# Transformer block with RWKV, attention and a routed 32-expert MLP

A Trainium2 kernel in Tile, and a series of changes to it. Each change is traced through the code, then its result is given.

The kernel projects 256 tokens through an RWKV branch and an attention branch, merges them, and routes each token to 4 of 32 experts. The expert loop handles 64 token places per expert: `gather` picks tokens by a one-hot matmul, `ffn_up` and `ffn_down` run the MLP, and `combine` adds gated results into `y`. Weights stream on the SP queue through a ring of 19 heap slots, and `load_next` refills slots in the order of `wseq`. `arrange` moves one overfull expert into column `TWO` so that its second block runs while its weights are present, and `further` handles any remaining blocks under `tc.If`. Tile generates all waits; the tags "we", "wz", "pm", "pf" and "pa" bound how many temporary tiles live at once.

## The inputs

The reference program's inputs, by name, type and shape:

~~~text
x: float32 [1, 256, 1024]
c: float32 [1, 1024]
ctx: float32 [1, 256, 1024]
c_ctx: float32 [1024]
w_ada: float32 [1, 1024, 6144]
b_ada: float32 [1, 6144]
g_pre_mix: float32 [1, 1024]
g_post_mix: float32 [1, 1024]
g_pre_ffn: float32 [1, 1024]
g_post_ffn: float32 [1, 1024]
w_in: float32 [1, 1024, 4736]
b_in: float32 [1, 4736]
mu_prev: float32 [1, 1920]
mu_next: float32 [1, 1920]
att_sinks: float32 [1, 8]
w0_f: float32 [1, 512]
w0_b: float32 [1, 512]
w2_f: float32 [1, 64, 512]
w2_b: float32 [1, 64, 512]
a0_f: float32 [1, 512]
a0_b: float32 [1, 512]
a2_f: float32 [1, 64, 512]
a2_b: float32 [1, 64, 512]
g2: float32 [1, 128, 512]
k_k: float32 [1, 512]
k_a: float32 [1, 512]
r_k: float32 [1, 8, 64]
ln_x_w: float32 [1, 512]
ln_x_b: float32 [1, 512]
w_up_att: float32 [1, 512, 1024]
w_up_rwkv: float32 [1, 512, 1024]
w_out: float32 [1, 1024, 1024]
w_router: float32 [1, 1024, 32]
b_router: float32 [1, 32]
w_gate_up: float32 [1, 32, 1024, 2048]
b_gate_up: float32 [1, 32, 2048]
w_down: float32 [1, 32, 1024, 1024]
b_down: float32 [1, 32, 1024]
~~~

## The kernel

This version passes the check below. Parts that the changes do not touch are left out, as marked.

~~~python
import math
from contextlib import ExitStack
import concourse.bass as bass
import concourse.tile as tile
from concourse import mybir
from concourse._compat import with_exitstack
F32 = mybir.dt.float32
F32R = mybir.dt.float32r
I32 = mybir.dt.int32
AF = mybir.ActivationFunctionType
ALU = mybir.AluOpType
PSUM = bass.MemoryType.PSUM
AX = mybir.AxisListType
D = 1024
T = 256
NE = 32
HD = 64
ATT_SCALE = HD ** -0.5
GN_EPS = 64e-5
RMS_EPS = 1e-6
LIMIT = 7.0
ALPHA = 1.702
EH = math.exp(-0.5)
SLOT = 64
TWO = 12
VAT = 14
FREE = 4
K0, WL, AL, V0, KA, VA, R0, GL, Q0, G0 = 0, 4, 5, 6, 10, 11, 12, 16, 17, 21
NT_IN = 37
ENG = ("PE", "DVE", "Activation", "Pool")
FILL = dict(k0=2.91, k1=2.86, k=1.75, f0=5.3, f1=5.0, i0=0.7, j=0.5, j1=2.88, c1=2.0, c2=2.04, c3=2.4, d1=1.5, d2=2.58, c4=2.1, g=4.49)
_PC = {}
def _layout():
    o = 0
    for name, n in (("c", 16), ("bada", 16), ("gpre", 8), ("rb", 17), ("mup", 17), ("mun", 17),
                    ("qb", 4), ("kb", 2), ("w0", 8), ("a0", 8), ("kk", 4), ("ka", 4), ("rk", 4),
                    ("lnw", 4), ("lnb", 4), ("gb", 16)):
        _PC[name] = (o, n)
        o += n
    return o
NPC = _layout()
CO = {}
def _clayout():
    o = 0
    for name, n in (("bones", 128), ("cen", 128), ("rot", 128), ("cos", 256), ("sin", 256),
                    ("am0", 128), ("am1", 128), ("sm0", 128), ("sm1", 128), ("scan", 256), ("hb", 128)):
        CO[name] = (o, n)
        o += n
    o = 2048
    for name, n in (("ident", 128), ("one", 2), ("sel", 2), ("tri", 128)):
        CO[name] = (o, n)
        o += n
    return o
NCO = _clayout()
@with_exitstack
def kernel_body(ctx: ExitStack, tc: tile.TileContext, A, out, dbg=None, stop=None):
    nc = tc.nc
    PE, V, S, G = nc.tensor, nc.vector, nc.scalar, nc.gpsimd
    dma = nc.sync.dma_start
    def mm(o, lhsT, rhs, start=True, stop=True):
        PE.matmul(o, lhsT, rhs, start=start, stop=stop)
    def show(name, ap):
        if dbg is not None and name in dbg:
            dma(dbg[name], ap)
    psum = ctx.enter_context(tc.tile_pool(name="psum", bufs=1, space=PSUM))
    heap = ctx.enter_context(tc.tile_pool(name="heap", bufs=1))
    work = ctx.enter_context(tc.tile_pool(name="work", bufs=1))
    keep = ctx.enter_context(tc.tile_pool(name="keep", bufs=1))
    dram = ctx.enter_context(tc.tile_pool(name="dram", bufs=1, space=bass.MemoryType.DRAM))
    banks = {"pm": 4, "pf": 2, "pa": 2}
    works = {"wz": 4, "we": 5}
    def view(t, shape, p0=0):
        n = 1
        for d in shape[1:]:
            n *= d
        v = t[p0:p0 + shape[0], 0:n]
        if len(shape) == 3:
            v = v.rearrange("p (a b) -> p a b", b=shape[2])
        elif len(shape) == 4:
            v = v.rearrange("p (a b c) -> p a b c", b=shape[2], c=shape[3])
        return v
    def bank(tag, shape=(128, 512)):
        return view(psum.tile([128, 512], F32, tag=tag, name=tag, bufs=banks[tag]), shape)
    def U(slot, name, shape=(128, 2048)):
        return view(heap.tile([128, 2048], F32, tag="u" + slot, name=name), shape)
    def W(tag, name, shape):
        return view(work.tile([128, 520], F32, tag=tag, name=name, bufs=works[tag]), shape)
    def small(name, n, bufs=2):
        return work.tile([128, n], F32, tag=name, name=name, bufs=bufs)
    def split_hi(eng, hi, src):
        if eng is S:
            S.activation(hi.bitcast(F32R), src, AF.Copy)
        else:
            eng.tensor_copy(hi.bitcast(F32R), src)
    def split_lo(eng, lo, src, hi):
        eng.tensor_tensor(lo.bitcast(F32R), src, hi, op=ALU.subtract)
    def mm3(o, lhsT, rhs, start=True, stop=True):
        (ah, al_), (bh, bl) = ([t.bitcast(F32R) for t in q] for q in (lhsT, rhs))
        mm(o, ah, bl, start, False)
        mm(o, ah, bh, False, False)
        mm(o, al_, bh, False, stop)
    cst2 = keep.tile([128, 132], F32, name="cst2")
    pc = keep.tile([128, NPC], F32, name="pc")
    dma(pc, A["pcol"])
    dma(cst2, A["cst"][:, 2048:2180])
    xin = []
# ... lines 107 to 119 left out
    def C(name, a=0, b=None):
        o, n = CO[name]
        t = cst
        if o >= 2048:
            t, o = cst2, o - 2048
        return t[:, o + a:o + (n if b is None else b)]
    def P(name, i=0, n=None):
        o, m = _PC[name]
        return pc[:, o + i:o + i + (1 if n is None else n)]
    ident = C("ident")
    silu = keep.tile([128, 8, 2], F32, name="silu")
    cT = keep.tile([128, 8, 32], F32, name="cT")
# ... lines 132 to 136 left out
    V.tensor_tensor(cT[:, :, 0:2], silu, cv, op=ALU.mult)
    def rms_scale(src, slot):
        junk = U(slot, "junk", (128, D))
        ss = small("ss", 2, 4)[:, 0:1]
        S.activation(junk, src, AF.Square, accum_out=ss)
        V.tensor_scalar(ss, ss, 1.0 / D, RMS_EPS, op0=ALU.mult, op1=ALU.add)
        S.activation(ss, ss, AF.Sqrt)
        V.reciprocal(ss, ss)
        return ss
    def mean_scale(ss):
        V.tensor_tensor(ss[:, 0:1], ss[:, 0:1], ss[:, 1:2], op=ALU.add)
        V.tensor_scalar(ss[:, 0:1], ss[:, 0:1], 1.0 / D, RMS_EPS, op0=ALU.mult, op1=ALU.add)
        S.activation(ss[:, 0:1], ss[:, 0:1], AF.Sqrt)
        V.reciprocal(ss[:, 0:1], ss[:, 0:1])
# ... lines 151 to 160 left out
    def transposes(ks):
        for k in ks:
            tp = bank("pm", (128, 4, 128))
            for i in range(4):
                PE.transpose(tp[:, i, :], xin[i][:, k * 128:(k + 1) * 128], ident)
            tpv = tp.rearrange("p (r a) b -> p r (a b)", r=2)
            for r in (1, 0):
                if k % 2:
                    S.activation(hraw[r][:, k], tpv[:, r], AF.Copy)
                else:
                    V.tensor_copy(hraw[r][:, k], tpv[:, r])
    mod = keep.tile([128, 2, 8, 2], F32, name="mod")
# ... lines 173 to 202 left out
    def prep(ti):
        if ti in win or ti >= NT_IN:
            return
        n = len(win)
        raw = raws[min(n // 2, 2)][:, n % 2]
        dma(raw, A["win"][ti])
        slot = ("w0", "w1", "a6", "a2", "q0", "a5", "x1")[n] if n < 7 else ("w0", "w1")[(n - 7) % 2]
        t = U(slot, "win", (128, 2, 1024))
        split_hi(S, t[:, 0], raw)
        split_lo((G, G, V, V, G, V)[n] if n < 6 else (G, V)[n % 2], t[:, 1], raw, t[:, 0])
        win[ti] = [t[:, q].rearrange("p (k c) -> p k c", c=128) for q in range(2)]
    def proj(ti, n, ps, ks):
        prep(ti)
        for k in ks:
            for r in range(n // 256):
                mm3(ps[:, r * 256:r * 256 + 256], [w[:, k] for w in win[ti]], [h[:, k] for h in hT[r]],
                    k == 0 and r == 0, k == 7 and r == n // 256 - 1)
        if 7 in ks:
            for t in range(ti + 1, ti + 4):
                if ti > 5:
                    prep(t)
    streams = []
    debt = [0.0]
    def fill(us):
        debt[0] = max(debt[0], 0.0) + us if debt[0] > 0 else debt[0] + us
        while debt[0] > 0 and streams:
            try:
                debt[0] -= next(streams[0])
            except StopIteration:
                streams.pop(0)
    def proj_g(ti, n, out, tag="pf"):
        ps = bank(tag, (128, n))
        step = 1024 // n
        for k in range(0, 8, step):
            proj(ti, n, ps, range(k, k + step))
            yield 1.35
        out.append(ps)
# ... lines 240 to 259 left out
    dpc = keep.tile([128, 66], F32, name="dpc")
# ... lines 261 to 271 left out
    hgb = keep.tile([128, 16], F32, name="hgb")
    V.tensor_scalar(hgb, P("gb", 0, 16), 0.5, None, op0=ALU.mult)
    sinks = keep.tile([128, 8], F32, name="sinks")
    dma(sinks, A["sinks"].partition_broadcast(128))
    def shifted_g(ti, n, dst):
        o = []
        yield from proj_g(ti, n, o)
        shifted(ti, n, dst, o[0])
# ... lines 280 to 291 left out
    dr_mod = dram.tile([4, 1024], F32, name="drmod")
# ... lines 293 to 327 left out
    def ada_first():
        for k in range(8):
            yield from ada_tile(0, k, ("b0", "b1", "j0", "j1", "x0", "s1")[k % 6])
    def mix(a, b):
        todo = [a, b]
        while todo:
            for g in list(todo):
                try:
                    yield next(g)
                except StopIteration:
                    todo.remove(g)
    def chain_of(*gs):
        for g in gs:
            yield from g
# ... lines 342 to 372 left out
    LCP = keep.tile([128, 4, 2, 8], F32, name="LCP")
    LCl = keep.tile([64, 2, 8, 8], F32, name="LCl")
# ... lines 375 to 377 left out
    dr_ch = dram.tile([2, 4, 128, 4, 448], F32, name="drch")
    dr_m = [dram.tile([2, 64, 8, 4, 64], F32, name=f"dm{s}") for s in range(2)]
    nfeat = [0]
    late = []
    def chunks(t):
        return t.rearrange("p (c t) -> p c t", t=64)
    def feat(s, j, d):
# ... lines 385 to 403 left out
        E = W("we", "E", (128, 520))
# ... lines 405 to 473 left out
    def rope(raw, dst):
        ps = bank("pf", (128, 256))
        mm(ps, C("rot"), raw)
        t = W("wz", "rt", (128, 256))
        V.tensor_tensor(t, ps, C("sin"), op=ALU.mult)
        G.tensor_tensor(dst, raw, C("cos"), op=ALU.mult)
        V.tensor_tensor(dst, dst, t, op=ALU.add)
# ... lines 481 to 508 left out
    def last_state(s):
        a, b = (5 * s, 5 + 3 * s)
        for par in range(2):
            G.tensor_copy(LCl[:, :, par:8:2, a:b].rearrange("p d j c -> p j d c"),
                          LCP[par * 64:par * 64 + 64, :, :, a:b])
    def gate_low():
        yield from shifted_g(GL, 256, gl)
        S.activation(gl, gl, AF.Tanh, scale=0.5)
        V.tensor_scalar(gl, gl, 0.5, 0.5, op0=ALU.mult, op1=ALU.add)
    gates = [[(kf, nkk)[i // 4][:, i % 4, 256 - 256 * b:512 - 256 * b] for i in range(8)] for b in range(2)]
    def gate(b, i):
        o = []
        yield from proj_g(G0 + 8 * b + i, 256, o)
        sg = gates[b][i]
        S.activation(sg, o[0], AF.Tanh, bias=hgb[:, 8 * b + i:8 * b + i + 1], scale=0.5)
        G.tensor_scalar(sg, sg, 0.5, 0.5, op0=ALU.mult, op1=ALU.add)
# ... lines 525 to 572 left out
    dr_x = [dram.tile([2, 128, 32, 32], F32, name=f"dx{s}") for s in range(2)]
    def join(s, t1, t2):
# ... lines 575 to 587 left out
        Z = [W("we", "Z", (128, 16, 32)) for _ in range(2)]
# ... lines 589 to 606 left out
        yield Tt
    rows = [slice(0, 64), slice(64, 128)]
    seen = set()
    def chain_step(s, i, fac, xu, Tt, nxt, first, last):
        cb0 = 4 - 4 * s
        cs = (i, 3 - i)
        x0 = [xu[0:64, :, c, :] for c in cs]
        if first:
            for d in range(2):
                G.memset(x0[d], 0.0)
        groups = (slice(0, 4), slice(4, 8))
        p1s = W("we", "p1s", (128, 8, 64))
        for g, hs in enumerate(groups):
            p1 = bank("pm", (128, 4, 64))
            for q in range(4):
                for d in range(2):
                    mm(p1[rows[d], q, :], fac(d, 4 * g + q)[0], xu[:, 4 * g + q, cs[d], :])
            if g == 0 and not first:
                V.tensor_copy(p1s[:, hs], p1)
            else:
                S.activation(p1s[:, hs], p1, AF.Copy)
        ex = [None, None]
        if not first and not last:
            for d in range(2):
                ex[d] = W("we", "ex", (64, 8, 64))
                G.tensor_tensor(ex[d], x0[d], LCl[:, d, :, 4 * s + i].unsqueeze(2).to_broadcast([64, 8, 64]),
                                op=ALU.mult)
        if s == 1:
            xs = W("we", "xs", (128, 2, 4, 64))
            for d in range(2):
                for par in range(2):
                    G.tensor_copy(xs[rows[par], d], xu[0:64, par:8:2, cs[d], :])
        fill(FILL["d1" if s else "c1"])
        for g, hs in enumerate(groups):
            u = bank("pm", (128, 4, 64))
            for q in range(4):
                for d in range(2):
                    h = 4 * g + q
                    mm(u[rows[d], q, :], Tt[rows[d], h * 4 + cs[d], :], p1s[rows[d], h, :])
            if first:
                S.activation(x0[0][:, hs], u[rows[0]], AF.Copy)
            else:
                V.tensor_copy(x0[0][:, hs], u[rows[0]])
            S.activation(x0[1][:, hs], u[rows[1]], AF.Copy)
        fill(FILL["d2" if s else "c2"])
        def states(g):
            xn = bank("pm", (128, 4, 64))
            for q in range(4):
                for d in range(2):
                    mm(xn[rows[d], q, :], fac(d, 4 * g + q)[1], xu[:, 4 * g + q, cs[d], :])
            return xn
        def write(g, xn):
            tile_n, cols_n = nxt
            for d in range(2):
                dst = tile_n[0:64, groups[g], cols_n[d], :]
                if ex[d] is not None:
                    V.tensor_tensor(dst, xn[rows[d]], ex[d][:, groups[g]], op=ALU.add)
                elif d == 0:
                    V.tensor_copy(dst, xn[rows[d]])
                else:
                    S.activation(dst, xn[rows[d]], AF.Copy)
        def sums(g):
            for d in range(2):
                for h in range(4 * g, 4 * g + 4):
                    j, par = divmod(h, 2)
                    pr = rows[par]
                    _, _, rside, r = fac(d, h)
                    mm(yp[pr, d, j, :], xs[pr, d, j, :], r, True, False)
                    mm(yp[pr, d, j, :], xu[:, h, cs[d], :], rside, False, True)
        xn = [None if last else states(g) for g in range(2)]
        if not last and (s == 0 or i != 1):
            for g in range(2):
                write(g, xn[g])
        if s == 1:
            yp = bank("pm", (128, 2, 4, 64))
            for g in range(2):
                sums(g)
                if i == 1:
                    write(g, xn[g])
            for d in range(2):
                c = cs[d]
                yv = yT[:, :, c * 64:c * 64 + 64]
                if c in seen:
                    V.tensor_tensor(yv, yp[:, d], yv, op=ALU.add)
                else:
                    seen.add(c)
                    V.tensor_copy(yv, yp[:, d])
        fill(FILL["c3"] if s == 0 else FILL["c4"])
    streams.append(att_keys())
    streams += [shifted_g(R0 + j, 256, rf[:, j]) for j in range(4)]
    feats(0, FILL["f0"], lambda i: list(ada_tile(1, i, "x1")))
    fill(1000.0)
    debt[0] = 0.0
    last_state(0)
    inv0 = inverse(0, U("h2", "Mu"), U("h3", "Xi"))
    streams += [gate_low(), att_queries()] + [gate(0, i) for i in range(8)]
    feats(1, FILL["f1"], lambda i: next(inv0, None) if i < 2 else None)
    last_state(1)
    bonv, ggate = ksum, rf
    def gate_rwkv():
        for j in range(4):
            ps = bank("pm", (128, 256))
            mm(ps, lora[:, 2, j * 128:(j + 1) * 128], gl)
            S.activation(ggate[:, j], ps, AF.Copy, scale=P("lnw", j))
            V.scalar_tensor_tensor(bonv[:, j], bonv[:, j], P("lnb", j), ps, op0=ALU.add, op1=ALU.mult)
    def parts(t, *ns):
        o = 0
        for n in ns:
            yield t[:, o:o + n]
            o += n
    attT = U("a6", "attT", (128, 2, 4, T))
    def attention():
        def scores(u):
            qt, j = divmod(u, 4)
            mc = slice(128, 256) if qt == 0 else slice(0, 128)
            qs = slice(qt * 128, qt * 128 + 128)
# ... lines 723 to 727 left out
            for g in range(2):
                ps = bank("pa")
                mm(ps, qT[rows[g], j, qs], kT[rows[g]])
                V.tensor_tensor(ps[:, mc], ps[:, mc], C(f"am{qt}"), op=ALU.add)
                V.tensor_reduce(nmx[:, g:g + 1], ps, AX.X, ALU.max)
                V.tensor_scalar(nmx[:, g:g + 1], nmx[:, g:g + 1], sk[:, g:g + 1], -1.0, op0=ALU.max, op1=ALU.mult)
                S.activation(pt[:, g], ps, AF.Exp, bias=nmx[:, g:g + 1], accum_out=rsum[:, g:g + 1])
            V.tensor_tensor(es, sk, nmx, op=ALU.add)
# ... lines 736 to 741 left out
        def turn(pb):
            pt, pT = view(pb[:, 0:1024], (128, 2, 512)), view(pb[:, 1024:2048], (128, 2, 4, 128))
            for g in range(2):
                ps = bank("pa", (128, 4, 128))
                for kc in range(4):
                    PE.transpose(ps[:, kc, :], pt[:, g, kc * 128:(kc + 1) * 128], ident)
                S.activation(pT[:, g], ps, AF.Copy)
        def values(u, pb):
            qt, j = divmod(u, 4)
            pT = view(pb[:, 1024:2048], (128, 2, 4, 128))
            ps = bank("pa", (128, 128))
            for kc in range(4):
                for g in range(2):
                    mm(ps[rows[g]], vt[:, kc, rows[g]], pT[:, g, kc], kc == 0, kc == 3)
            ts = slice(qt * 128, qt * 128 + 128)
            split_hi(S, attT[:, 0, j, ts], ps)
            split_lo(V, attT[:, 1, j, ts], ps, attT[:, 0, j, ts])
# ... lines 759 to 781 left out
    def fac0(i):
        return lambda d, h: (sc0[d][:, h, (i, 3 - i)[d], :], bkt0[d][:, h, (i, 3 - i)[d], :], None, None)
# ... lines 784 to 788 left out
    def prep_up(slot):
        i = len(wu)
        raw = raws[2][:, i % 2]
        dma(raw, A["wup"][:, i])
        t = U(slot, "wu", (128, 2, 1024))
        split_hi(S, t[:, 0], raw)
        split_lo((G, V)[i % 2], t[:, 1], raw, t[:, 0])
        wu.append((t[:, 0], t[:, 1]))
    mg = U("a1", "merged", (128, 8, 256))
    def up(b, t, src):
        ps = bank("pf", (128, 256))
        for k in range(4):
            mm3(ps, [w[:, t * 128:(t + 1) * 128] for w in wu[4 * b + k]], [src[:, q, k] for q in range(2)],
                k == 0, k == 3)
        if b == 0:
            V.tensor_tensor(gates[0][t], ps, gates[0][t], op=ALU.mult)
        else:
            V.tensor_tensor(mg[:, t], ps, gates[1][t], op=ALU.mult)
            G.tensor_tensor(mg[:, t], mg[:, t], gates[0][t], op=ALU.add)
    def up_att():
        for t in range(8):
            up(0, t, attT)
            yield 1.35
    def prep_ups():
        for slot in ("w0", "w1", "h0", "h1", "s0", "s1", "h2", "a2"):
            prep_up(slot)
        yield 0.0
    mcol = mod.rearrange("p a k r -> p (a k r)")[:, 0:24].rearrange("p (a k) -> p a k", k=8)
    x2t = U("q0", "x2", (128, 2, D))
    x2 = [x2t[:, i] for i in range(2)]
    def lines(src, k0, w, ps, first, last):
        tp = bank("pa", (128, 4, 128))
        for k in range(4):
            PE.transpose(tp[:, k], src[:, k * 128:(k + 1) * 128], ident)
        t = W("wz", "lT", (128, 4, 128))
        S.activation(t, tp, AF.Copy)
        yield 0.9
        for k in range(4):
            mm(ps, t[:, k], w[:, k0 + k], first and k == 0, last and k == 3)
        yield 0.4
# ... lines 829 to 858 left out
    def fac1(ct):
        def f(d, h):
            j, par = divmod(h, 2)
            t = ct[d]
            return (t[:, j, par * 128:par * 128 + 64], t[:, j, 256 + par * 64:320 + par * 64],
                    t[:, j, par * 128 + 64:par * 128 + 128], t[rows[par], j, 384:448])
        return f
    yr = []
    def group_norm(c0, step):
        def part(t):
            return t.rearrange("p j (c t) -> p j c t", t=64)[:, :, c0:c0 + step + 1:step]
# ... lines 870 to 891 left out
        V.tensor_tensor(cen, cen, part(bonv), op=ALU.add)
        if not yr:
            yr.append(U("x0", "yr", (128, 2, 4, T)))
        split_hi(S, part(yr[0][:, 0]), cen)
        split_lo(V, part(yr[0][:, 1]), cen, part(yr[0][:, 0]))
        yield 0.9
    for i in range(4):
        ct = []
        for d in range(2):
            t = U((("x1", "j1"), ("b0", "b1"))[i % 2][d], "ct", (128, 4, 448))
            dma(t, dr_ch[d, (i, 3 - i)[d]])
            ct.append(t)
        chain_step(1, i, fac1(ct), xu1, Tt1, (xu1, (i + 1, 2 - i)), False, i == 3)
        if i == 2:
            streams[0] = mix(streams[0], group_norm(1, 1))
# ... lines 907 to 919 left out
    dr_x2 = dram.tile([T, D], F32, name="drx2")
# ... lines 921 to 924 left out
    rt = keep.tile([128, 2, 3, NE], F32, name="rt")
    posm, mask, gate = rt[:, :, 0], rt[:, :, 1], rt[:, :, 2]
    lg = small("lg", 2 * NE, 1).rearrange("p (i e) -> p i e", i=2)
    ss, Lm, mc = {}, {}, {}
    def outp(i, h, *others):
# ... lines 930 to 936 left out
        if h == 0:
            ss[i] = small("ss", 2, 4)
            Lm[i] = bank("pf", (128, NE))
        S.activation(W("wz", "mj", (128, 512)), mx, AF.Square, accum_out=ss[i][:, h:h + 1])
        mc[i, h] = W("we", "mc", (128, 512))
        S.activation(mc[i, h], mx, AF.Copy)
        V.tensor_tensor(m1[i][:, hs], mx, Gm[:, hs], op=ALU.mult)
    def logits(i, h):
        yield
        yield from lines(mc[i, h], 4 * h, wrG, Lm[i], h == 0, h == 1)
    def norms(i):
        s2 = small("ss", 2, 4)
        for h in range(2):
            hs = slice(h * 512, h * 512 + 512)
            V.scalar_tensor_tensor(x2[i][:, hs], m1[i][:, hs], ss[i][:, 0:1], x2[i][:, hs], op0=ALU.mult, op1=ALU.add)
            S.activation(W("wz", "mj", (128, 512)), x2[i][:, hs], AF.Square, accum_out=s2[:, h:h + 1])
            (G, V)[h].tensor_tensor(hf[i][:, hs], x2[i][:, hs], Af[:, hs], op=ALU.mult)
        l = lg[:, i]
        V.scalar_tensor_tensor(l, Lm[i], ss[i][:, 0:1], Lx[:, i], op0=ALU.mult, op1=ALU.add)
        mean_scale(s2)
        return s2
    def finish(i, s2, h):
        hs = slice(h * 512, h * 512 + 512)
        t = hf[i][:, hs]
        if h == 0:
            S.activation(t, t, AF.Copy, scale=s2[:, 0:1])
            G.tensor_tensor(t, t, Sf[:, hs], op=ALU.add)
        else:
            V.scalar_tensor_tensor(t, t, s2[:, 0:1], Sf[:, hs], op0=ALU.mult, op1=ALU.add)
    def top4(i, s2):
        l = lg[:, i]
        V.scalar_tensor_tensor(l, l, s2[:, 0:1], brr, op0=ALU.mult, op1=ALU.add)
        m8 = small("m8", 8)
        V.max(m8, l)
        V.tensor_copy(m4[i][:, 0:4], m8[:, 0:4])
        r = small("rep", NE)
        V.match_replace(r, m4[i], l, -3.0e38)
        V.tensor_tensor(mask[:, i], r, l, op=ALU.not_equal)
        V.tensor_scalar(l, l, m8[:, 0:1], None, op0=ALU.subtract)
    def places(i):
        ps = bank("pm", (128, NE))
        if i == 1:
            mm(ps, ones, mask[:, 0], True, False)
        mm(ps, tri, mask[:, i], i == 0, True)
        V.scalar_tensor_tensor(posm[:, i], ps, 1.0, mask[:, i], op0=ALU.add, op1=ALU.mult)
    wring = ["b0", "b1", "x1", "j1", "j0", "c", "a2", "t0", "h2", "x0", "a3", "a4", "w0", "w1", "h0", "h1", "a1", "q0",
             "h3"]
    nw = [0]
    wtiles = {}
    wfree = list(wring)
    rows = {}
    wslot = {}
    def load_weights(e, t, slot, start, row):
        w = U(slot, "wx", (128, 2, 1024) if t >= 8 else (128, 2048))
        src = A["wgu"][row, t] if t < 8 else A["wdn"][row, t - 8]
        if not isinstance(row, int):
            src = src.rearrange("o p c -> (o p) c" if t < 8 else "o p a c -> (o p) a c")
        start(w, src)
        wtiles[e, t] = w
        wslot[e, t] = slot
    wseq = [(e - t // 8, t) for e in range(NE + 1) for t in range(12) if (e > 0 or t < 8) and (e < NE or t >= 8)]
    def load_next(n=NE):
        for e, t in wseq[nw[0]:nw[0] + min(n, len(wfree))]:
            load_weights(e, t, wfree.pop(0), dma, rows[e] if e in rows else e)
            nw[0] += 1
    def used(e, ts):
        wfree.extend(wslot[e, t] for t in ts)
    def select(e, n):
        oh = W("we", "oh", (128, 2, n * SLOT))
        for i in range(2):
            V.tensor_tensor(oh[:, i].rearrange("p (n s) -> p n s", s=SLOT), iota.unsqueeze(1).to_broadcast([128, n, SLOT]),
                            posm[:, i, e:e + n].unsqueeze(2).to_broadcast([128, n, SLOT]), op=ALU.is_equal)
        return oh
    region.close()
    region.enter_context(tc.manual_schedule(engines={getattr(mybir.EngineType, n) for n in ENG}))
    m4 = [small("m4", 8) for _ in range(2)]
    for i in range(2):
        G.memset(m4[i], -3.0e38)
    iota = keep.tile([128, SLOT], F32, name="iota")
    G.iota(iota, pattern=[[1, SLOT]], base=1, channel_multiplier=0, allow_small_or_imprecise_dtypes=True)
    ones = W("we", "ones", (128, 128))
    G.memset(ones, 1.0)
    outp(0, 0)
    outp(0, 1, logits(0, 0))
# ... lines 1021 to 1028 left out
    g = logits(1, 1)
    next(g)
    mean_scale(ss[1])
    for _ in g:
        pass
    s2 = norms(1)
    top4(1, s2)
    finish(1, s2, 0)
    finish(1, s2, 1)
    places(0)
    places(1)
    oh = select(0, 4)
    dma(dr_x2.rearrange("(i p) d -> p i d", p=128), x2t)
    show("hf", hft)
    region.close()
    gs = small("gs", 2, 1)
    S.activation(lg, lg, AF.Exp)
    V.tensor_tensor(lg, lg, mask, op=ALU.mult)
    V.tensor_reduce(gs, lg, AX.X, ALU.add)
    V.reciprocal(gs, gs)
    V.tensor_tensor(gate, lg, gs.unsqueeze(2).to_broadcast([128, 2, NE]), op=ALU.mult)
    ps = bank("pm", (128, NE))
    for i in range(2):
        mm(ps, ones, mask[:, i], i == 0, i == 1)
    vend, vfirst, voff, idf = (pc[:, a * NE:a * NE + NE] for a in range(4))
    more = keep.tile([128, NE], F32, name="more")
    V.tensor_scalar(more, ps, float(SLOT), None, op0=ALU.is_gt)
    for b in (2, 3):
        V.scalar_tensor_tensor(more, ps, float(b * SLOT), more, op0=ALU.is_gt, op1=ALU.add)
    G.iota(idf, pattern=[[1, NE]], base=0, channel_multiplier=0, allow_small_or_imprecise_dtypes=True)
    show("rt", rt)
    if stop == "router":
        return
    load_next()
    bgu = W("we", "bgu", (128, 2, NE, 8))
    dma(bgu, A["bgu"])
    scr = U("s0", "scr", (128, 4, 512))
    y = U("a5", "y", (128, 2, D))
    G.memset(y, 0.0)
    def add_biases():
        bdn = [W("we", "bdn", (32, 512)) for _ in range(2)]
        for h in range(2):
            G.dma_start(bdn[h], A["bdn"][:, h * 512:(h + 1) * 512])
        for i in range(2):
            ps = bank("pf", (32, 128))
            PE.transpose(ps, gate[:, i], ident)
            gT = W("wz", "gT", (32, 128))
            V.tensor_copy(gT, ps)
            for h in range(2):
                ps = bank("pa")
                mm(ps, gT, bdn[h])
                V.tensor_tensor(y[:, i, h * 512:(h + 1) * 512], ps, y[:, i, h * 512:(h + 1) * 512], op=ALU.add)
    def gather(oh, dst):
        w = oh.shape[2]
        per = 512 // w
        for k0 in range(0, 8, per):
            n = min(per, 8 - k0)
            ps = bank("pa", (128, n, w))
            for k in range(n):
                for i in range(2):
                    mm(ps[:, k, :], hf[i][:, (k0 + k) * 128:(k0 + k + 1) * 128], oh[:, i], i == 0, i == 1)
            S.activation(dst[:, k0:k0 + n], ps, AF.Copy)
    def ffn_up(e, xT, dst, bias):
        gu = [bank("pm"), bank("pm")]
        for k in range(8):
            for m in range(2):
                for h in range(2):
                    c = m * 1024 + h * 512
                    mm(gu[m][h * 64:h * 64 + 64], xT[:, k], wtiles[e, k][:, c:c + 512], k == 0, k == 7)
        gus = [W("wz", f"gus{m}", (128, 512)) for m in range(2)]
        S.activation(gus[0], gu[0], AF.Copy)
        V.tensor_copy(gus[1], gu[1])
        f = []
        for m in range(2):
            ps = bank("pf", (128, 4, 128))
            for b in range(4):
                PE.transpose(ps[:, b, :], gus[m][:, b * 128:(b + 1) * 128], ident)
            t = W("wz", f"f{m}", (128, 8, 64))
            V.tensor_tensor(t, ps.rearrange("p b (h s) -> p (b h) s", h=2),
                            bias[:, m].unsqueeze(2).to_broadcast([128, 8, 64]), op=ALU.add)
            f.append(t)
        g, u = f
        V.tensor_scalar(g, g, LIMIT, None, op0=ALU.min)
        V.tensor_scalar(u, u, LIMIT, -LIMIT, op0=ALU.min, op1=ALU.max)
        sg = W("wz", "sgm", (128, 8, 64))
        S.activation(sg, g, AF.Tanh, scale=0.5 * ALPHA)
        V.scalar_tensor_tensor(sg, sg, 1.0, g, op0=ALU.add, op1=ALU.mult)
        V.scalar_tensor_tensor(dst.rearrange("p (k s) -> p k s", s=64), u, 1.0, sg, op0=ALU.add, op1=ALU.mult)
    def ffn_down(e, hT, yt, par, both=False):
        hT = hT.rearrange("p (b h s) -> p b h s", h=2, s=64)
        dn = bank("pa")
        for k in range(8):
            hh, b = divmod(k, 4)
            for n in range(2):
                ro = (n ^ par) * 64
                mm(dn[ro:ro + 64], hT[:, b, hh], wtiles[e, 8 + k // 2][:, k % 2, n * 512:(n + 1) * 512], k == 0, k == 7)
        pr = slice(par * 64, par * 64 + 64)
        for n in range(2):
            ro = (n ^ par) * 64
            if n == 1 and both:
                V.tensor_scalar(yt[n][pr], dn[ro:ro + 64], 0.5, None, op0=ALU.mult)
            else:
                S.activation(yt[n][pr], dn[ro:ro + 64], AF.Copy, scale=0.5)
    def token_gates(og, rows):
        ps = bank("pf", (128, 2, 128))
        for i in range(2):
            PE.transpose(ps[0:rows, i], og[:, i], ident)
        gt = W("wz", "gt", (128, 2, 128))
        S.activation(gt[0:rows], ps[0:rows], AF.Copy)
        return gt[0:rows]
    def pair_gates(e):
        og = W("we", "og", (128, 2, 2 * SLOT))
        for i in range(2):
            for n in range(2):
                V.tensor_scalar(og[:, i, n * SLOT:(n + 1) * SLOT], iota, posm[:, i, e + n:e + n + 1],
                                gate[:, i, e + n:e + n + 1], op0=ALU.is_equal, op1=ALU.mult)
        return token_gates(og, 128)
    def combine(gt, yt):
        for i in range(2):
            for n in range(2):
                ps = bank("pa")
                mm(ps, gt[:, i], yt[n])
                V.tensor_tensor(y[:, i, n * 512:(n + 1) * 512], ps, y[:, i, n * 512:(n + 1) * 512], op=ALU.add)
    spb = hgb
    spo = cT.rearrange("p k r -> p (k r)").rearrange("p (q i s) -> p q i s", q=2, s=SLOT)
    NV = T * 4 // SLOT - 1
    place = pc[:, 4 * NE:4 * NE + 2]
    kept = []
    ids = keep.tile([1, NE], I32, name="ids")
    nv = keep.tile([1, 1], I32, name="nv")
    def arrange():
        q = W("wz", "aq", (128, 512))
        hot, rest, s = (q[:, a * NE:a * NE + NE] for a in range(3))
        col = q[:, 128:192]
        one = q[:, 192:192 + NE]
        sw = W("wz", "sw", (128, 512))
        G.memset(one, 1.0)
        V.tensor_scalar(s, more, 0.0, None, op0=ALU.is_gt)
        G.memset(hot, 0.0)
        V.tensor_tensor_scan(hot[:, FREE:NE], one[:, FREE:NE], s[:, FREE:NE], 0.0, ALU.mult, ALU.add)
        V.scalar_tensor_tensor(hot[:, FREE:NE], hot[:, FREE:NE], 1.0, s[:, FREE:NE], op0=ALU.is_equal, op1=ALU.mult)
        V.tensor_reduce(col[:, 0:1], hot, AX.X, ALU.add)
        V.scalar_tensor_tensor(hot[:, TWO:TWO + 1], hot[:, TWO:TWO + 1], 1.0, col[:, 0:1], op0=ALU.add, op1=ALU.subtract)
        V.tensor_scalar(rest, hot, -1.0, 1.0, op0=ALU.mult, op1=ALU.add)
        def swap(a, n):
            h, r = (t.unsqueeze(1).to_broadcast([128, n, NE]) for t in (hot, rest))
            w = sw[:, 0:n * NE].rearrange("p (n e) -> p n e", e=NE)
            was = col[:, 0:n]
            V.tensor_tensor(w, a, h, op=ALU.mult)
            V.tensor_reduce(was, w, AX.X, ALU.add)
            V.tensor_tensor(w, a[:, :, TWO:TWO + 1].to_broadcast([128, n, NE]), h, op=ALU.mult)
            V.tensor_tensor(a, a, r, op=ALU.mult)
            V.tensor_tensor(a, a, w, op=ALU.add)
            V.tensor_copy(a[:, :, TWO], was)
        swap(idf.unsqueeze(1), 1)
        V.tensor_copy(ids, idf[0:1])
        swap(more.unsqueeze(1), 1)
        swap(posm, 2)
        swap(gate, 2)
        for m in range(2):
            swap(bgu[:, m].rearrange("p e k -> p k e"), 8)
        V.tensor_scalar(more[:, TWO:TWO + 1], more[:, TWO:TWO + 1], -1.0, 0.0, op0=ALU.add, op1=ALU.max)
        V.tensor_tensor_scan(vend, one, more, 0.0, ALU.mult, ALU.add)
        V.tensor_tensor(vfirst, vend, more, op=ALU.subtract)
        V.tensor_copy(voff, vfirst)
        V.tensor_scalar(voff[:, TWO:TWO + 1], voff[:, TWO:TWO + 1], -1.0, None, op0=ALU.add)
        V.tensor_copy(nv, vend[0:1, NE - 1:NE])
        regs = nc.values_load_multi_w_load_instructions(ids[0:1, FREE:NE], [mybir.EngineType.SP], min_val=0, max_val=NE - 1)[1]
        for e in range(FREE, NE):
            rows[e] = bass.ds(regs[e - FREE], 1)
    def second(par):
        o = spo[:, par]
        for i in range(2):
            V.tensor_scalar(place[:, i:i + 1], posm[:, i, TWO:TWO + 1], -float(SLOT), None, op0=ALU.add)
            if par:
                V.tensor_scalar(o[:, i], iota, place[:, i:i + 1], gate[:, i, TWO:TWO + 1], op0=ALU.is_equal, op1=ALU.mult)
            else:
                V.tensor_scalar(o[:, i], iota, place[:, i:i + 1], None, op0=ALU.is_equal)
        return o
    def further(nvr, v=0):
        with tc.If(nvr > v):
            q = W("wz", "vq", (128, 512))
            hot, t, g, at = q[:, 0:NE], *(q[:, a:a + 64].rearrange("p (i e) -> p i e", i=2) for a in (64, 128)), q[:, 192:192 + NE]
            col = q[:, 256:264]
            ev = col[:, 4:5].bitcast(I32)
            V.tensor_scalar(hot, vend, float(v), None, op0=ALU.is_gt)
            V.scalar_tensor_tensor(hot, vfirst, float(v), hot, op0=ALU.is_le, op1=ALU.mult)
            hot2 = hot.unsqueeze(1).to_broadcast([128, 2, NE])
            V.tensor_tensor(at, idf, hot, op=ALU.mult)
            V.tensor_reduce(col[:, 5:6], at, AX.X, ALU.add)
            V.tensor_copy(ev, col[:, 5:6])
            er = nc.values_load_multi_w_load_instructions(ev[0:1], [mybir.EngineType.Pool], min_val=0, max_val=NE - 1)[1][0]
            for i in range(12):
                load_weights(NE + v, i, kept[i % len(kept)], G.dma_start, bass.ds(er, 1))
            V.scalar_tensor_tensor(t, voff.unsqueeze(1).to_broadcast([128, 2, NE]), float(SLOT), posm, op0=ALU.mult, op1=ALU.add)
            V.tensor_tensor(t, t, hot2, op=ALU.mult)
            V.tensor_reduce(col[:, 0:2], t, AX.X, ALU.add)
            V.tensor_scalar(col[:, 0:2], col[:, 0:2], -float(SLOT * (v + 1)), None, op0=ALU.add)
            V.tensor_tensor(g, gate, hot2, op=ALU.mult)
            V.tensor_reduce(col[:, 2:4], g, AX.X, ALU.add)
            for i in range(2):
                V.tensor_scalar(spo[:, 0, i], iota, col[:, i:i + 1], None, op0=ALU.is_equal)
                V.tensor_scalar(spo[:, 1, i], iota, col[:, i:i + 1], col[:, 2 + i:3 + i], op0=ALU.is_equal, op1=ALU.mult)
            bias = spb[:, 0:16].rearrange("p (m k) -> p m k", m=2)
            bw = W("wz", "bw", (128, 512)).rearrange("p (m k e) -> p m k e", m=2, e=NE)
            for m in range(2):
                V.tensor_tensor(bw[:, m], bgu[:, m].rearrange("p e k -> p k e"), hot.unsqueeze(1).to_broadcast([128, 8, NE]), op=ALU.mult)
                V.tensor_reduce(bias[:, m], bw[:, m], AX.X, ALU.add)
            x1 = scr[:, 3].rearrange("p (k s) -> p k s", s=64)
            gather(spo[:, 0], x1)
            ffn_up(NE + v, x1, scr[:, 2], bias)
            y1 = [W("wz", f"y1{n}", (128, 512)) for n in range(2)]
            ffn_down(NE + v, scr[:, 2], y1, 0)
            combine(token_gates(spo[:, 1], 64), [t[0:64] for t in y1])
            if v + 1 < NV:
                further(nvr, v + 1)
    xT = U("s1", "xT", (128, 8, 256))
    for e in range(NE):
        r = e % 4
        if e == 0 or e == 2:
            gather(oh[:, :, e * 64:e * 64 + 128], xT[:, :, e * 64:e * 64 + 128])
        if e == 2:
            add_biases()
            arrange()
        ffn_up(e, xT[:, :, r * 64:r * 64 + 64], scr[:, e % 2], bgu[:, :, e])
        if e == TWO:
            x1 = scr[:, 3].rearrange("p (k s) -> p k s", s=64)
            gather(second(0), x1)
            ffn_up(e, x1, scr[:, 2], bgu[:, :, e])
        used(e, range(8))
        load_next(8)
        if e > 0:
            if e % 2 == 1:
                yt = [W("we", "yt", (128, 512)) for _ in range(2)]
            ffn_down(e - 1, scr[:, (e - 1) % 2], yt, (e - 1) % 2)
            if e % 2 == 0:
                combine(pair_gates(e - 2), yt)
            if e == TWO + 1:
                y1 = [W("wz", f"y1{n}", (128, 512)) for n in range(2)]
                ffn_down(TWO, scr[:, 2], y1, 0)
                combine(token_gates(second(1), 64), [t[0:64] for t in y1])
            used(e - 1, range(8, 12))
            if e == VAT:
                kept += [wfree.pop() for _ in range(3)]
            load_next()
            if e == VAT:
                further(nc.values_load_multi_w_load_instructions(nv[0:1, 0:1], min_val=0, max_val=NV)[1][0])
                wfree.extend(kept)
        if r == 3 and e < NE - 1:
            oh = select(e + 1, 4)
            gather(oh, xT)
    x2t = U("j0", "x2b", (128, 2, D))
    dma(x2t, dr_x2.rearrange("(i p) d -> p i d", p=128))
    Gf = U("c", "Gf", (128, D))
    dma(Gf, dr_mod[3:4].partition_broadcast(128))
    gt = pair_gates(NE - 2)
    region.enter_context(tc.manual_schedule(engines={getattr(mybir.EngineType, n) for n in ENG}))
    S.activation(small("ss", 2, 4)[:, 0:1], gt[:, 0, 0:1], AF.Sqrt)
    yp = [[bank("pm") for n in range(2)] for i in range(2)]
    for i in range(2):
        for n in range(2):
            mm(yp[i][n], ident, y[:, i, n * 512:(n + 1) * 512], True, False)
    ffn_down(NE - 1, scr[:, 1], yt, 1, True)
    ss = [small("ss", 2, 4) for i in range(2)]
    for i in range(2):
        for n in range(2):
            hs = slice(n * 512, n * 512 + 512)
            mm(yp[i][n], gt[:, i], yt[n], False, True)
            S.activation(W("wz", "mj", (128, 512)), yp[i][n], AF.Square, accum_out=ss[i][:, n:n + 1])
            V.tensor_tensor(y[:, i, hs], yp[i][n], Gf[:, hs], op=ALU.mult)
        mean_scale(ss[i])
        for n in range(2):
            hs = slice(n * 512, n * 512 + 512)
            V.scalar_tensor_tensor(y[:, i, hs], y[:, i, hs], ss[i][:, 0:1], x2t[:, i, hs], op0=ALU.mult, op1=ALU.add)
            dma(out[i * 128:(i + 1) * 128, hs], y[:, i, hs])
    region.close()
# ... lines 1305 to 1308 left out
    def cols(v):
        return np.asarray(v).reshape(-1, 128).T
# ... lines 1311 to 1350 left out
    def put(name, v):
        a, n = CO[name]
        cst[:, a:a + n] = v
# ... lines 1354 to 1407 left out
def kernel(**inputs):
# ... lines 1409 to 1412 left out
    for name, a in pack(inputs).items():
        arrays[f"in_{name}_dram"] = a
        args[name] = nc.dram_tensor(f"in_{name}_dram", a.shape, mybir.dt.from_np(a.dtype), kind="ExternalInput").ap()
    out = nc.dram_tensor("out_0_dram", (T, D), F32, kind="ExternalOutput").ap()
# ... lines 1417 to 1421 left out
~~~

## The check

Each version is built for the chip and then run in the instruction-level simulator with its race detector on. The run must end, and the outputs must be finite and agree with the reference within bounds. A version can fail by a data race (a PSUM bank conflict among them), a semaphore race, a deadlock, NaN or inf, wrong values, a read of memory that it has not written, or a refusal by the build. The simulator fills memory that was never written with NaN and refuses most reads of bytes that still belong to an earlier tile. Tile gives a tile its slot at its first write; tiles of one tag take their slots in the order in which the code first writes them, while other ready work may be reordered; a deadlock over slots is found when the kernel is built.

## Change 1, to the kernel above

~~~diff
--- before.py
+++ after.py
@@ -1247,9 +1247,6 @@
         r = e % 4
         if e == 0 or e == 2:
             gather(oh[:, :, e * 64:e * 64 + 128], xT[:, :, e * 64:e * 64 + 128])
-        if e == 2:
-            add_biases()
-            arrange()
         ffn_up(e, xT[:, :, r * 64:r * 64 + 64], scr[:, e % 2], bgu[:, :, e])
         if e == TWO:
             x1 = scr[:, 3].rearrange("p (k s) -> p k s", s=64)
@@ -1274,6 +1271,9 @@
             if e == VAT:
                 further(nc.values_load_multi_w_load_instructions(nv[0:1, 0:1], min_val=0, max_val=NV)[1][0])
                 wfree.extend(kept)
+        if e == 1:
+            add_biases()
+            arrange()
         if r == 3 and e < NE - 1:
             oh = select(e + 1, 4)
             gather(oh, xT)
~~~

The change moves `add_biases()` and `arrange()` from the start of iteration `e == 2`, after its `gather`, to the end of iteration `e == 1`. Two things are to be checked: whether both `bdn` tiles can get "we" slots while `bgu`, `oh` and `yt` hold theirs, and whether every weight load issued before `arrange` is for an expert that its swaps leave in place.

Tag "we" has 5 buffers. At the end of `e == 1` four are held: `bgu`, read by the `ffn_up(e, ...)` of every later iteration; `oh` from `select(0, 4)`, whose columns 128 to 255 the `gather` of `e == 2` reads; and both `yt`, which `ffn_down` and `combine` of `e == 2` still use. `bdn[0]` takes the fifth, so the DMA into `bdn[1]` waits.

The second "pa" bank of `add_biases` is first written by `mm(ps, gT, bdn[h])` with `h == 1`, which needs `bdn[1]`. Banks of one tag are first written in code order, so all later "pa" banks wait: that of `i == 1`, the last reader of `bdn[0]`, the two of `gather`, which would release `oh`, and those that would release `yt`. The circle is `bdn[1]`, `oh`, `gather`, "pa" order, `bdn[1]`. Without `gather`, `ffn_up(2)` has no input, and expert 2's weights keep "b1" and the slots after it.

Loads before `arrange` number 19 + 8 + 8 + 4 = 39 and end at `(3, 6)`. `hot` starts at `FREE`, 4, so they are untouched by the swaps.

Verdict: it deadlocks.

Result: the version deadlocked.

~~~text
DeadlockException: Deadlock detected!
Tile bdn_5172 (needed by I-5174, InstDMACopy from kernel.py::1071) is waiting for a slot of tag 'we' of pool 'work' (bufs=5); all of that tag's slots are held by bdn_5171, bgu_4966, oh_4933, yt_5142, yt_5143.
Tile wx_5579 (needed by I-5580, InstDMACopy from kernel.py::994) is waiting for a slot of tag 'ub1' of pool 'heap' (bufs=1); all of that tag's slots are held by wx_5054.
Tile wx_5581 (needed by I-5582, InstDMACopy from kernel.py::994) is waiting for a slot of tag 'ux1' of pool 'heap' (bufs=1); all of that tag's slots are held by wx_5056.
Tile wx_5583 (needed by I-5584, InstDMACopy from kernel.py::994) is waiting for a slot of tag 'uj1' of pool 'heap' (bufs=1); all of that tag's slots are held by wx_5058.
[cut]
~~~

## Change 2, to the kernel above

~~~diff
--- before.py
+++ after.py
@@ -667,12 +667,12 @@
                     S.activation(dst, xn[rows[d]], AF.Copy)
         def sums(g):
             for d in range(2):
-                for h in range(4 * g, 4 * g + 4):
-                    j, par = divmod(h, 2)
-                    pr = rows[par]
-                    _, _, rside, r = fac(d, h)
-                    mm(yp[pr, d, j, :], xs[pr, d, j, :], r, True, False)
-                    mm(yp[pr, d, j, :], xu[:, h, cs[d], :], rside, False, True)
+                for j in range(2 * g, 2 * g + 2):
+                    f = [fac(d, 2 * j + par) for par in range(2)]
+                    for par, pr in enumerate(rows):
+                        mm(yp[pr, d, j, :], xs[pr, d, j, :], f[par][3], True, False)
+                    for par, pr in enumerate(rows):
+                        mm(yp[pr, d, j, :], xu[:, 2 * j + par, cs[d], :], f[par][2], False, True)
         xn = [None if last else states(g) for g in range(2)]
         if not last and (s == 0 or i != 1):
             for g in range(2):
@@ -985,6 +985,14 @@
     wtiles = {}
     wfree = list(wring)
     rows = {}
+    def expert(e):
+        if e < FREE:
+            return e
+        if e not in rows:
+            rows[e] = bass.ds(nc.values_load_multi_w_load_instructions(
+                ids[0:1, e:e + 1], [mybir.EngineType.SP], min_val=0, max_val=NE - 1)[1][0], 1)
+        return rows[e]
+    ids = keep.tile([1, NE], I32, name="ids")
     wslot = {}
     def load_weights(e, t, slot, start, row):
         w = U(slot, "wx", (128, 2, 1024) if t >= 8 else (128, 2048))
@@ -997,7 +1005,7 @@
     wseq = [(e - t // 8, t) for e in range(NE + 1) for t in range(12) if (e > 0 or t < 8) and (e < NE or t >= 8)]
     def load_next(n=NE):
         for e, t in wseq[nw[0]:nw[0] + min(n, len(wfree))]:
-            load_weights(e, t, wfree.pop(0), dma, rows[e] if e in rows else e)
+            load_weights(e, t, wfree.pop(0), dma, expert(e))
             nw[0] += 1
     def used(e, ts):
         wfree.extend(wslot[e, t] for t in ts)
@@ -1038,7 +1046,7 @@
     places(0)
     places(1)
     oh = select(0, 4)
-    dma(dr_x2.rearrange("(i p) d -> p i d", p=128), x2t)
+    G.dma_start(dr_x2.rearrange("(i p) d -> p i d", p=128), x2t)
     show("hf", hft)
     region.close()
     gs = small("gs", 2, 1)
@@ -1154,7 +1162,6 @@
     NV = T * 4 // SLOT - 1
     place = pc[:, 4 * NE:4 * NE + 2]
     kept = []
-    ids = keep.tile([1, NE], I32, name="ids")
     nv = keep.tile([1, 1], I32, name="nv")
     def arrange():
         q = W("wz", "aq", (128, 512))
@@ -1193,9 +1200,6 @@
         V.tensor_copy(voff, vfirst)
         V.tensor_scalar(voff[:, TWO:TWO + 1], voff[:, TWO:TWO + 1], -1.0, None, op0=ALU.add)
         V.tensor_copy(nv, vend[0:1, NE - 1:NE])
-        regs = nc.values_load_multi_w_load_instructions(ids[0:1, FREE:NE], [mybir.EngineType.SP], min_val=0, max_val=NE - 1)[1]
-        for e in range(FREE, NE):
-            rows[e] = bass.ds(regs[e - FREE], 1)
     def second(par):
         o = spo[:, par]
         for i in range(2):
~~~

The change reorders the matmuls in `sums` by row half, loads each expert id through `expert` when `load_next` needs it, and stores `dr_x2` from the Pool queue. Two things are to be checked: whether each pair of matmuls into `yp` still accumulates with both row halves' groups open, and whether `expert` reads `ids` only after `arrange` has written it.

`yp` is one bank of 2 × 4 × 64 fp32 columns. `rows[0]` is partitions 0 to 63, two quadrants, and `rows[1]` the other two. The Trainium skill's PSUM page says that a starting matmul clears the written-bits of its bank only in the quadrants it writes, so the start of one half leaves the other half's open group alone. Within a half, the closing matmul of each `j` precedes the next start. `f[par][3]` and `f[par][2]` are the former `r` and `rside`, and `2 * j + par` covers the same four heads.

Before `arrange`, `load_next` issues 19 + 8 + 8 + 4 = 39 entries, ending at `(3, 6)`; `expert` returns plain integers for these. The next call, after `arrange` in `e == 2`, reaches `(4, 0)`, so the first read of `ids` follows `V.tensor_copy(ids, idf[0:1])` and Tile orders the two. `rows` then keeps one value per expert.

`G.dma_start` reads `x2t` as before: the weight `(0, 9)` gets slot "q0" only after that access releases it, and the later read of `dr_x2` depends on the store.

Verdict: it passes the check.

Result: the version passed the check.

## Change 3, to the kernel above

~~~diff
--- before.py
+++ after.py
@@ -1172,7 +1172,7 @@
         V.tensor_scalar(rest, hot, -1.0, 1.0, op0=ALU.mult, op1=ALU.add)
         def swap(a, n):
             h, r = (t.unsqueeze(1).to_broadcast([128, n, NE]) for t in (hot, rest))
-            w = sw[:, 0:n * NE].rearrange("p (n e) -> p n e", e=NE)
+            w = W("wz", "sw", (128, 512))[:, 0:n * NE].rearrange("p (n e) -> p n e", e=NE)
             was = col[:, 0:n]
             V.tensor_tensor(w, a, h, op=ALU.mult)
             V.tensor_reduce(was, w, AX.X, ALU.add)
~~~

The change gives each call of `swap` its own "wz" tile for `w`, and leaves the shared `sw` tile in `arrange` created but unused. Two things are to be checked: whether every `swap` call can get a "wz" slot while the `aq` tile keeps its own, and whether the outer `sw`, which nothing writes, leaves slot allocation and the build undisturbed.

Tag "wz" has 4 buffers. `aq` is first written by `G.memset(one, 1.0)` and stays held until the scan into `vend` has read `one`. `swap` runs six times: for `idf`, `more`, `posm`, `gate` and twice for `bgu`. Each tile is first written by `V.tensor_tensor(w, a, h, op=ALU.mult)` and last read by `V.tensor_tensor(a, a, w, op=ALU.add)` in the same call, all on V.

Three slots therefore serve six tiles, each of which can be released without anything from a later call. The earlier "wz" tiles, `gT` in `add_biases` and those of `ffn_up(1)`, have their last readers before `arrange`, so no slot waits on work behind it. The largest `w` is 8 × 32 = 256 columns of 512, and the first multiply writes all of it, so no unwritten byte is read.

The outer `sw` is a `tile()` call without a write. A slot is given at the first write, so this tile takes none and has no place in the tag's order. `swap` no longer names it, and every value is computed as before.

Verdict: it passes the check.

Result: the version passed the check.
